# A change to a kernel

A Trainium2 kernel in Tile. Each change is traced through the code before it is run; then its result is given, and at the end why.

## The reference

~~~python
import jax, jax.numpy as jnp
from jax import lax
import numpy as np
D_MODEL = 1024
BATCH = 1
SEQ = 1024
DEPTH = 2
HEAD_DIM = 64
GRID_W = 64
D_FOURIER = D_MODEL // 4
D_LRU = 3 * D_MODEL // 8
D_NA = D_MODEL - D_FOURIER - D_LRU
D_MIX = D_FOURIER + D_LRU + D_NA
N_FOURIER_GROUPS = D_FOURIER // HEAD_DIM
N_LRU_HEADS = D_LRU // HEAD_DIM
N_NA_HEADS = D_NA // HEAD_DIM
D_IN = D_FOURIER + 2 * D_LRU + 3 * D_NA
CONV_W = 4
CONV_PAD_LEFT = 2
CONV_PAD_RIGHT = CONV_W - 1 - CONV_PAD_LEFT
LRU_C = 8.0
NA_KH = 8
NA_KW = 16
D_FF = -(-(8 * D_MODEL) // (3 * 256)) * 256
N_MOD = 6
EPS = 1e-6
kernel_name = "hybrid_fnet_rglru_natten_encoder"
def rms_norm(x, g):
    xf = x.astype(jnp.float32)
    y = xf * lax.rsqrt(jnp.mean(xf * xf, axis=-1, keepdims=True) + EPS)
    return (y * g.astype(jnp.float32)).astype(x.dtype)
def modulate(h, shift, scale):
    return h * (1 + scale[:, None, :]) + shift[:, None, :]
def fourier_mix(u, w_map):
    B, S, _ = u.shape
    ug = u.astype(jnp.float32).reshape(B, S, N_FOURIER_GROUPS, HEAD_DIM)
    f = jnp.real(jnp.fft.fft2(ug, axes=(1, 3), norm="ortho")).astype(u.dtype)
    y = jnp.einsum('bsgd,gde->bsge', f, w_map)
    return y.reshape(B, S, D_FOURIER)
def centred_depthwise_conv(u, w, b):
    S = u.shape[1]
    up = jnp.pad(u, ((0, 0), (CONV_PAD_LEFT, CONV_PAD_RIGHT), (0, 0)))
    y = sum(w[k] * up[:, k:k + S, :] for k in range(CONV_W))
    return y + b
def _linear_recurrence_combine(left, right):
    a_l, b_l = left
    a_r, b_r = right
    return a_l * a_r, a_r * b_l + b_r
def rg_lru_direction(u, w_a, b_a, w_x, b_x, lam, reverse):
    B, S, _ = u.shape
    uh = u.reshape(B, S, N_LRU_HEADS, HEAD_DIM)
    ra = jnp.einsum('bshd,hde->bshe', uh, w_a).reshape(B, S, D_LRU) + b_a
    rx = jnp.einsum('bshd,hde->bshe', uh, w_x).reshape(B, S, D_LRU) + b_x
    r = jax.nn.sigmoid(ra.astype(jnp.float32))
    i = jax.nn.sigmoid(rx.astype(jnp.float32))
    log_a = -LRU_C * r * jax.nn.softplus(-lam.astype(jnp.float32))
    a = jnp.exp(log_a)
    bterm = jnp.sqrt(-jnp.expm1(2.0 * log_a)) * (i * u.astype(jnp.float32))
    _, h = lax.associative_scan(_linear_recurrence_combine, (a, bterm), axis=1, reverse=reverse)
    return h
def neighbourhood_attention(q, k, v, rpb):
    B, S, H, dh = q.shape
    rows = S // GRID_W
    kh = min(NA_KH, rows)
    kw = NA_KW
    qg = q.reshape(B, rows, GRID_W, H, dh) * (HEAD_DIM ** -0.5)
    kg = k.reshape(B, rows, GRID_W, H, dh)
    vg = v.reshape(B, rows, GRID_W, H, dh)
    row_start = jnp.clip(jnp.arange(rows) - kh // 2, 0, rows - kh)
    cols = jnp.arange(GRID_W)
    col_start = jnp.clip(cols - kw // 2, 0, GRID_W - kw)
    col_idx = col_start[:, None] + jnp.arange(kw)[None, :]
    dc = col_idx - cols[:, None] + (NA_KW - 1)
    bias_c = rpb[:, :, dc]
    def one_row(r):
        rs = row_start[r]
        k_band = lax.dynamic_slice_in_dim(kg, rs, kh, axis=1)
        v_band = lax.dynamic_slice_in_dim(vg, rs, kh, axis=1)
        k_win = k_band[:, :, col_idx]
        v_win = v_band[:, :, col_idx]
        q_row = lax.dynamic_index_in_dim(qg, r, axis=1, keepdims=False)
        s = jnp.einsum('bqhd,brqkhd->bhqrk', q_row, k_win)
        dr = rs + jnp.arange(kh) - r + (NA_KH - 1)
        bias = jnp.transpose(bias_c[:, dr], (0, 2, 1, 3))
        s = s.astype(jnp.float32) + bias.astype(jnp.float32)
        p = jax.nn.softmax(s.reshape(B, H, GRID_W, kh * kw), axis=-1)
        p = p.reshape(B, H, GRID_W, kh, kw).astype(v.dtype)
        return jnp.einsum('bhqrk,brqkhd->bqhd', p, v_win)
    out = lax.map(one_row, jnp.arange(rows, dtype=jnp.int32))
    return jnp.transpose(out, (1, 0, 2, 3, 4)).reshape(B, S, H * dh)
def setup_inputs(seed: int = 0) -> dict:
    key = jax.random.key(seed)
    ks = jax.random.split(key, 24)
    f32 = jnp.float32
    def nrm(k, shape, scale):
        return jax.random.normal(k, shape, f32) * scale
    u = jax.random.uniform(ks[12], (DEPTH, 2, D_LRU), f32, minval=0.9, maxval=0.999)
    s = u ** (1.0 / LRU_C)
    lam = jnp.log(s) - jnp.log1p(-s)
    return {
        "x": nrm(ks[0], (BATCH, SEQ, D_MODEL), 1.0),
        "c": nrm(ks[1], (BATCH, D_MODEL), 1.0),
        "w_ada": nrm(ks[2], (DEPTH, D_MODEL, N_MOD * D_MODEL), 0.5 * D_MODEL ** -0.5),
        "b_ada": nrm(ks[3], (DEPTH, N_MOD * D_MODEL), 0.02),
        "g_mix": 1.0 + nrm(ks[4], (DEPTH, D_MODEL), 0.02),
        "g_ffn": 1.0 + nrm(ks[5], (DEPTH, D_MODEL), 0.02),
        "w_in": nrm(ks[6], (DEPTH, D_MODEL, D_IN), D_MODEL ** -0.5),
        "w_fourier": nrm(ks[7], (DEPTH, N_FOURIER_GROUPS, HEAD_DIM, HEAD_DIM), HEAD_DIM ** -0.5),
        "conv_w": nrm(ks[8], (DEPTH, CONV_W, D_LRU), 0.5),
        "conv_b": nrm(ks[9], (DEPTH, D_LRU), 0.02),
        "lru_w_a": nrm(ks[10], (DEPTH, 2, N_LRU_HEADS, HEAD_DIM, HEAD_DIM), HEAD_DIM ** -0.5),
        "lru_b_a": nrm(ks[11], (DEPTH, 2, D_LRU), 0.02),
        "lru_w_x": nrm(ks[13], (DEPTH, 2, N_LRU_HEADS, HEAD_DIM, HEAD_DIM), HEAD_DIM ** -0.5),
        "lru_b_x": nrm(ks[14], (DEPTH, 2, D_LRU), 0.02),
        "lru_lambda": lam,
        "na_rpb": nrm(ks[15], (DEPTH, N_NA_HEADS, 2 * NA_KH - 1, 2 * NA_KW - 1), 0.1),
        "w_out": nrm(ks[16], (DEPTH, D_MIX, D_MODEL), D_MIX ** -0.5),
        "w_ffn_gate": nrm(ks[17], (DEPTH, D_MODEL, D_FF), D_MODEL ** -0.5),
        "w_ffn_up": nrm(ks[18], (DEPTH, D_MODEL, D_FF), D_MODEL ** -0.5),
        "w_ffn_down": nrm(ks[19], (DEPTH, D_FF, D_MODEL), D_FF ** -0.5),
        "g_final": 1.0 + nrm(ks[20], (D_MODEL,), 0.02),
    }
def reference(x, c, w_ada, b_ada, g_mix, g_ffn, w_in, w_fourier, conv_w, conv_b,
              lru_w_a, lru_b_a, lru_w_x, lru_b_x, lru_lambda, na_rpb, w_out,
              w_ffn_gate, w_ffn_up, w_ffn_down, g_final):
    B, S, _ = x.shape
    c_act = jax.nn.silu(c)
    o1 = D_FOURIER
    o2 = o1 + D_LRU
    o3 = o2 + D_LRU
    o4 = o3 + D_NA
    o5 = o4 + D_NA
    for l in range(DEPTH):
        mod = c_act @ w_ada[l] + b_ada[l]
        sh1, sc1, gt1, sh2, sc2, gt2 = jnp.split(mod, N_MOD, axis=-1)
        h = modulate(rms_norm(x, g_mix[l]), sh1, sc1)
        p = h @ w_in[l]
        p_f, p_x, p_g = p[..., :o1], p[..., o1:o2], p[..., o2:o3]
        q = p[..., o3:o4].reshape(B, S, N_NA_HEADS, HEAD_DIM)
        k = p[..., o4:o5].reshape(B, S, N_NA_HEADS, HEAD_DIM)
        v = p[..., o5:].reshape(B, S, N_NA_HEADS, HEAD_DIM)
        y_f = fourier_mix(p_f, w_fourier[l])
        u = centred_depthwise_conv(p_x, conv_w[l], conv_b[l])
        h_fwd = rg_lru_direction(u, lru_w_a[l, 0], lru_b_a[l, 0], lru_w_x[l, 0],
                                 lru_b_x[l, 0], lru_lambda[l, 0], reverse=False)
        h_bwd = rg_lru_direction(u, lru_w_a[l, 1], lru_b_a[l, 1], lru_w_x[l, 1],
                                 lru_b_x[l, 1], lru_lambda[l, 1], reverse=True)
        y_l = jax.nn.gelu(p_g) * (h_fwd + h_bwd).astype(p_g.dtype)
        y_n = neighbourhood_attention(q, k, v, na_rpb[l])
        y = jnp.concatenate([y_f, y_l, y_n], axis=-1) @ w_out[l]
        x = x + gt1[:, None, :] * y
        h = modulate(rms_norm(x, g_ffn[l]), sh2, sc2)
        f = (jax.nn.silu(h @ w_ffn_gate[l]) * (h @ w_ffn_up[l])) @ w_ffn_down[l]
        x = x + gt2[:, None, :] * f
    return rms_norm(x, g_final)
_drawn_inputs = setup_inputs
def setup_inputs(seed=0):
    import zlib
    import numpy as np
    out = dict(_drawn_inputs(seed))
    spreads = {}
    factors = {'g_mix': 4.521,
     'g_ffn': 7.461,
     'lru_b_a': 8.0,
     'lru_b_x': 8.0,
     'na_rpb': 8.0,
     'g_final': 2.909}
    for name, (base, spread) in spreads.items():
        noise = np.random.default_rng([zlib.crc32(name.encode()), seed]).standard_normal(out[name].shape)
        drawn = base * np.exp(spread * noise) if base else spread * noise
        out[name] = __import__('jax').numpy.asarray(drawn.astype(out[name].dtype))
    for name, factor in factors.items():
        out[name] = (out[name] * factor).astype(out[name].dtype)
    return out
~~~

## The kernel

This version passes the check below. Parts that the changes do not touch are left out, as marked.

~~~python
import numpy as np
import concourse.bass as bass
import concourse.tile as tile
from concourse import mybir
F32 = mybir.dt.float32
F32R = mybir.dt.float32r
AF = mybir.ActivationFunctionType
ALU = mybir.AluOpType
P = 128
S = 1024
D = 1024
HALF = 512
DEPTH = 2
GW = 64
ROWS = 16
NFF = 22
FF_GROUPS = [(0, 8), (8, 15), (15, 22)]
NEG = -1.0e30
EPS = 1e-6
U = 1024
CONST = 900
T_F, T_X, T_G, T_Q, T_K = 0, 2, 5, 8, 11
V_GMIX, V_GFFN, V_CW, V_CB, V_BA, V_BX, V_LAM, V_ADA, V_N = 0, 8, 16, 28, 31, 37, 43, 49, 97
NS = ((0, 512), (512, 512))
FILL = (0, 1, 0, 1, 1, 1, 1)
TAIL = ((0, 512), (512, 256), (768, 256))
class Ring:
    def __init__(self, items):
        self.items = list(items)
        self.i = 0
    def __call__(self):
        r = self.items[self.i % len(self.items)]
        self.i += 1
        return r
def key_pairs(rp):
    if rp < 2:
        return 0, 4
    if rp > 5:
        return 4, 4
    return rp - 2, 5
class Trunk:
    def __init__(self, tc, sb, ps, dr, I, out):
        self.tc, self.nc, self.I, self.out = tc, tc.nc, I, out
        self.FA = sb.tile([P, 15 * U + CONST], F32, name="plain")
        self.RA = sb.tile([P, 20 * U], F32R, name="rounded")
        self.PS = ps.tile([P, 8, 512], F32, name="psum")
        self.xs = dr.tile([8, P, S], F32, name="xspill")
        self.X0 = 0
        self.WR = Ring((8 + i) * U for i in range(3))
        self.T0 = 11 * U
        self.M0 = 13 * U
        self.cptr = 15 * U
        self.WH = Ring((16 + 2 * i) * U for i in range(2))
        self.TR = Ring(self.T0 + i * HALF for i in range(4))
        self.ps_all = Ring(range(8))
        self.ps_mm = Ring([0, 1])
        self.steps = None
        self.bgn = 0
    def f(self, off, n, p0=0, p1=P):
        return self.FA[p0:p1, off:off + n]
    def const(self, n):
        o = self.cptr
        self.cptr += n
        assert self.cptr <= 15 * U + CONST
        return o
    def bank(self, b, n=512, p0=0, p1=P):
        return self.PS[p0:p1, b, :n]
    def x(self, k, n):
        c0, w = n
        return self.f(self.X0 + k * U + c0, w)
    def y(self, j, c0=0, n=S, p0=0, p1=P):
        return self.f(self.X0 + j * U + c0, n, p0, p1)
    def h(self, k, n, lo):
        o = (8 * lo + k) * U + n[0]
        return self.RA[:, o:o + n[1]]
    def mm(self, out, lhsT, rhs, start, stop):
        self.nc.tensor.matmul(out=out, lhsT=lhsT, rhs=rhs, start=start, stop=stop)
    def mm3(self, out, lh, ll, rh, rl, start, stop):
        self.mm(out, lh, rh, start, False)
        self.mm(out, lh, rl, False, False)
        self.mm(out, ll, rh, False, stop)
    def act(self, out, in_, func, **kw):
        self.nc.scalar.activation(out=out, in_=in_, func=func, **kw)
    def tt(self, out, a, b, op):
        self.nc.vector.tensor_tensor(out=out, in0=a, in1=b, op=op)
    def stt(self, out, a, s, b, op0, op1):
        self.nc.vector.scalar_tensor_tensor(out=out, in0=a, scalar=s, in1=b, op0=op0, op1=op1)
    def ts(self, out, a, s1, op0, s2=None, op1=None):
        kw = {} if op1 is None else dict(op1=op1)
        self.nc.vector.tensor_scalar(out=out, in0=a, scalar1=s1, scalar2=s2, op0=op0, **kw)
    def split(self, src, hi, lo):
        self.act(hi, src, AF.Copy)
        self.tt(lo, src, hi.bitcast(F32), ALU.subtract)
    def w_load(self, src, n):
        def go():
            raw, o = self.f(self.WR(), n), self.WH()
            hi, lo = self.RA[:, o:o + n], self.RA[:, o + U:o + U + n]
            self.nc.sync.dma_start(out=raw, in_=src)
            self.split(raw, hi, lo)
            return hi, lo
        return go
    def fetch(self):
        self.nxt = next(self.stream, None)
        if self.nxt is not None:
            self.nxtw = self.nxt[0]()
    def pull(self):
        fn, w = self.nxt[1], self.nxtw
        self.fetch()
        self.bg(self.bgn)
        yield from fn(w)
    def run(self, njobs):
        for _ in range(njobs):
            for _ in self.pull():
                pass
    def run_with(self, njobs, side, every):
        i = 0
        for _ in range(njobs):
            for _ in self.pull():
                i += 1
                if i % every == 0:
                    next(side, None)
    def pieces(self, njobs):
        for _ in range(njobs):
            yield from self.pull()
    def setup(self):
        nc = self.nc
        self.vec = self.const(2 * V_N + 8)
        self.ident = self.const(P)
        self.ones = self.const(P)
        self.mod = [self.const(48) for _ in range(DEPTH)]
        self.coef = [self.const(16) for _ in range(DEPTH)]
        self.lam8 = [self.const(12) for _ in range(DEPTH)]
        self.tiny = self.const(36)
        self.st = Ring(self.const(4) for _ in range(12))
        nc.scalar.dma_start(out=self.f(self.T0 + 3 * U, U, 0, 1), in_=self.I["c"])
        nc.scalar.dma_start(out=self.f(self.vec, 2 * V_N + 8), in_=self.I["vecs"])
        nc.scalar.dma_start(out=self.f(self.ident, P), in_=self.I["ident"])
        nc.vector.memset(self.f(self.ones, P), 1.0)
        self.epsc = self.const(1)
        self.dg3 = self.const(P)
        nc.vector.memset(self.f(self.epsc, 1), EPS)
        for i in range(2):
            self.mm(self.bank(i), self.f(self.ones, P, 0, 1), self.f(self.T0 + 3 * U + i * HALF, HALF, 0, 1), True, True)
    def silu_c(self):
        self.act(self.f(self.M0, U).rearrange("p (a b) -> p a b", a=2), self.PS[:, 0:2, :], AF.Silu)
    def v(self, l, j, n=1):
        return self.f(self.vec + l * V_N + j, n)
    def softplus(self, l):
        lam = self.v(l, V_LAM, 6)
        t = [self.f(self.tiny + 6 * i, 6) for i in range(6)]
        o = self.lam8[l]
        self.ts(t[0], lam, -1.0, ALU.mult)
        self.tt(t[1], lam, t[0], ALU.max)
        self.act(t[2], t[1], AF.Exp, scale=-1.0)
        self.ts(t[3], t[2], 2.0, ALU.add)
        self.nc.vector.reciprocal(out=t[3], in_=t[3])
        self.tt(t[2], t[2], t[3], ALU.mult)
        self.tt(t[3], t[2], t[2], ALU.mult)
        self.ts(t[4], t[3], 1.0 / 19, ALU.mult, 1.0 / 17, ALU.add)
        for q in (15, 13, 11, 9, 7, 5, 3, 1):
            self.tt(t[4], t[4], t[3], ALU.mult)
            self.ts(t[4], t[4], 1.0 / q, ALU.add)
        self.tt(t[4], t[4], t[2], ALU.mult)
        self.ts(t[0], t[0], 0.0, ALU.max)
        self.stt(t[4], t[4], 2.0, t[0], ALU.mult, ALU.add)
        self.ts(self.f(o, 6), t[4], 8.0, ALU.mult)
        self.ts(self.f(o + 6, 6), t[4], -8.0, ALU.mult)
    def mod_coef(self, l, which):
        sc = self.f(self.mod[l] + (8 if which == 0 else 32), 8)
        g = self.v(l, V_GMIX if which == 0 else V_GFFN, 8)
        self.stt(self.f(self.coef[l] + 8 * which, 8), sc, 1.0, g, ALU.add, ALU.mult)
    def matvec(self, raw, l, col):
        self.nc.vector.tensor_tensor_reduce(out=raw, in0=raw, in1=self.f(self.M0, U), op0=ALU.mult, op1=ALU.add,
                                            scale=1.0, scalar=0.0, accum_out=self.f(self.mod[l] + col, 1))
    def mod_steps(self, seq):
        raw = self.f(self.M0 + U, U)
        todo = [(l, c, j) for l, c in seq for j in range(8 * c, 8 * c + 8)]
        for i, (l, c, j) in enumerate(todo):
            self.nc.sync.dma_start(out=raw, in_=self.I["ada"][l, j])
            yield
            self.matvec(raw, l, j)
            if j % 8 == 7:
                m = self.f(self.mod[l] + 8 * c, 8)
                self.tt(m, m, self.v(l, V_ADA + 8 * c, 8), ALU.add)
    def bg(self, n):
        for _ in range(n):
            if self.steps is not None and next(self.steps, 0) == 0:
                self.steps = None
    def bg_all(self):
        while self.steps is not None:
            self.bg(1)
    def sumsq(self, n, k, acc, s, eng):
        if k == 0:
            self.act(acc, self.x(k, n), AF.Square)
        else:
            self.act(s, self.x(k, n), AF.Square)
            eng.tensor_tensor(out=acc, in0=acc, in1=s, op=ALU.add)
    def rstd(self, n, acc, ss, bank, eng=None):
        for k in range(8):
            self.sumsq(n, k, acc, ss[k % 2], eng or self.nc.vector)
        yield
        self.rstd_end(n, acc, bank)
    def rstd_end(self, n, acc, bank):
        b = self.bank(bank, n[1])
        self.mm(b, self.f(self.ones, P), acc, True, True)
        self.act(acc, b, AF.Sqrt, scale=1.0 / D, bias=self.f(self.epsc, 1))
        self.nc.vector.reciprocal(out=acc, in_=acc)
    def h_tile(self, l, which, n, k, t, rs, eng=None):
        (eng or self.nc.vector).tensor_tensor(out=t, in0=self.x(k, n), in1=rs, op=ALU.mult)
        self.h_mod(l, which, n, k, t)
    def h_mod(self, l, which, n, k, t):
        hi, lo = self.h(k, n, 0), self.h(k, n, 1)
        kw = dict(scale=self.f(self.coef[l] + 8 * which + k, 1), bias=self.f(self.mod[l] + 24 * which + k, 1))
        self.act(hi, t, AF.Identity, **kw)
        self.act(t, t, AF.Identity, **kw)
        self.tt(lo, t, hi.bitcast(F32), ALU.subtract)
    def norm(self, l, which, n, bank, eng=None):
        acc = self.f(self.T0 + n[0], HALF)
        ts = [self.f(self.T0 + HALF * i, HALF) for i in (2, 3)]
        yield from self.rstd(n, acc, ts, bank, eng)
        for k in range(8):
            self.h_tile(l, which, n, k, ts[k % 2], acc, eng)
        yield
    def proj(self, w, n, bank, evac):
        b = self.bank(bank)
        for k in range(8):
            c = slice(k * P, k * P + P)
            self.mm3(b, w[0][:, c], w[1][:, c], self.h(k, n, 0), self.h(k, n, 1), k == 0, k == 7)
            if k == 7:
                evac(b)
            yield
    def jobs(self):
        for l in range(DEPTH):
            yield from self.mix_jobs(l)
            yield from self.ffn_jobs(l)
    def w_in_job(self, l, t, ns, banks, evac):
        def fn(w):
            for n in ns:
                yield from self.proj(w, n, banks(), lambda b, n=n: evac(t, n, b))
        return self.w_load(self.I["w_in"][l, t], U), fn
    def mix_jobs(self, l):
        job = lambda t, ns: self.w_in_job(l, t, ns, self.ps_mm, self.evac_tile)
        if l:
            for n in NS:
                for t in (T_X, T_X + 1, T_X + 2, T_G):
                    yield job(t, (n,))
            for t in (T_G + 1, T_G + 2):
                yield job(t, NS)
        for t in (T_F, T_F + 1)[l == 0:]:
            yield job(t, NS)
        yield from self.v_jobs(l)
        qk = lambda t, s, bk: self.w_in_job(l, t, NS, bk, self.qk_evac(s))
        yield qk(T_Q, 0.125, self.ps_mm)
        yield from self.dft_jobs(l)
        yield qk(T_K, 1.0, self.ps_mm)
        for pr in (1, 2):
            yield qk(T_Q + pr, 0.125, Ring([0]))
            yield qk(T_K + pr, 1.0, Ring([0]))
        yield from self.w_out_jobs(l)
    def evac_tile(self, t, n, b):
        j = t if t < T_X else (t + 3 if t < T_G else t - 3)
        self.act(self.y(j, *n), b, AF.Copy)
    def start(self):
        nc, l = self.nc, 0
        A, B = NS
        xq = iter([(n, k) for n in NS for k in range(8)])
        def load_x(cnt):
            for _ in range(cnt):
                n, k = next(xq)
                nc.sync.dma_start(out=self.x(k, n), in_=self.I["xT"][k, :, n[0]:n[0] + n[1]])
        tiles = (T_X, T_X + 1, T_X + 2, T_G, T_G + 1, T_G + 2, T_F)
        NT = len(tiles)
        NW = NT * P
        with self.tc.tile_pool(name="start", bufs=1) as pool:
            WT = pool.tile([P, 12 * NW], F32R, name="startw")
            AT = pool.tile([P, 5 * U], F32, name="starta")
            raws = Ring([AT[:, i * U:(i + 1) * U] for i in range(5)] + [self.f(self.M0 + U, U)])
            wts = []
            acc, accb = [self.f(self.T0 + HALF * i, HALF) for i in range(2)]
            ts = [self.f(self.T0 + HALF * i, HALF) for i in (2, 3)]
            tb = [AT[:, i * HALF:(i + 1) * HALF] for i in range(4)]
            b1 = self.f(self.tiny, 8)
            def fetch(k):
                rs = [raws() for _ in range(2)]
                for i in range(2):
                    nc.sync.dma_start(out=rs[i], in_=self.I["ada"][0, 8 * (1 - i) + k])
                raw = self.f(self.WR(), NW)
                nc.sync.dma_start(out=raw, in_=self.I["w_in0"][k])
                return rs, raw
            def prep(k, rs, raw):
                if k < 2:
                    o = self.WH.items[k]
                    hi, lo = self.RA[:, o:o + NW], self.RA[:, o + NW:o + 2 * NW]
                else:
                    o = (k - 2) * 2 * NW
                    hi, lo = WT[:, o:o + NW], WT[:, o + NW:o + 2 * NW]
                wts.append((hi, lo))
                self.matvec(rs[0], 0, 8 + k)
                self.matvec(rs[1], 0, k)
                self.stt(self.f(self.coef[0] + k, 1), self.f(self.mod[0] + 8 + k, 1), b1[:, k:k + 1],
                         self.v(0, V_GMIX + k, 1), ALU.add, ALU.mult)
                m = self.f(self.mod[0] + k, 1)
                self.tt(m, m, self.v(0, V_ADA + k, 1), ALU.add)
                if k == 0:
                    self.rstd_end(A, acc, 7)
                self.split(raw, hi, lo)
            def prods(n, k, i, b):
                hi, lo = wts[k]
                c = slice(i * P, i * P + P)
                self.mm3(self.bank(b), hi[:, c], lo[:, c], self.h(k, n, 0), self.h(k, n, 1), k == 0, k == 7)
                if k == 7:
                    self.evac_tile(tiles[i], n, self.bank(b))
            with self.tc.manual_schedule(engines={mybir.EngineType.DVE, mybir.EngineType.Activation,
                                                  mybir.EngineType.Pool}):
                load_x(8)
                for q in range(8):
                    self.sumsq(A, q, acc, ts[q % 2], nc.vector)
                    if q == 3:
                        self.silu_c()
                self.ts(b1, self.v(0, V_ADA + 8, 8), 1.0, ALU.add)
                got = [fetch(0), fetch(1), fetch(2)]
                load_x(4)
                for k in range(10):
                    if k < 8:
                        prep(k, *got[k])
                        if k < 5:
                            got.append(fetch(k + 3))
                        if k == 0:
                            load_x(4)
                        self.h_tile(0, 0, A, k, ts[k % 2], acc, nc.gpsimd if k else nc.vector)
                    if 3 <= k < 7:
                        for q in (2 * k - 6, 2 * k - 5):
                            self.sumsq(B, q, accb, ts[q % 2], nc.gpsimd)
                    if k >= 2:
                        if k == 9:
                            for q in range(3):
                                self.h_tile(0, 0, B, q, tb[q % 4], accb, nc.gpsimd)
                        for i in range(NT):
                            prods(A, k - 2, i, i)
                        if k == 7:
                            self.rstd_end(B, accb, 7)
                for q in range(3, 8):
                    self.h_tile(0, 0, B, q, tb[q % 4], accb, nc.gpsimd)
            self.steps = self.mod_steps([(0, 2), (0, 4), (0, 3)])
            for k in range(8):
                for i in range(2):
                    prods(B, k, i, (7, 0)[i])
            self.softplus(0)
            self.softplus(1)
            for i in range(2, NT - 2):
                for k in range(8):
                    prods(B, k, i, i - 1)
            for k in range(8):
                if k == 2:
                    self.fetch()
                for i in range(NT - 2, NT):
                    prods(B, k, i, i - 1)
    def lru_conv(self, l, j):
        px = self.y(5 + j)
        u = self.f(self.T0 + (j % 2) * U, S)
        cw = lambda k: self.v(l, V_CW + k * 3 + j, 1)
        self.act(u, px, AF.Identity, scale=cw(2), bias=self.v(l, V_CB + j, 1))
        for k, s in ((0, -2), (1, -1), (3, 1)):
            a, b = max(0, -s), S - max(0, s)
            self.stt(u[:, a:b], px[:, a + s:b + s], cw(k), u[:, a:b], ALU.mult, ALU.add)
        return u
    def lru(self, l, RT, FT):
        nc = self.nc
        R = lambda i, c0, n: RT[:, i * U + c0:i * U + c0 + n]
        F = lambda i: FT[:, i * U:(i + 1) * U]
        banks = Ring([2, 4])
        for j in range(3):
            u = self.lru_conv(l, j)
            raw = self.f(self.WR(), HALF)
            nc.sync.dma_start(out=raw, in_=self.I["lru_w"][l, j])
            self.split(raw, R(2, 0, HALF), R(2, HALF, HALF))
            self.split(u, R(0, 0, S), R(1, 0, S))
            yield
            for d in range(2):
                for q in range(2):
                    b0 = banks()
                    w = (2 * d + q) * P
                    for n in NS:
                        self.mm3(self.bank(b0 + n[0] // HALF), R(2, w, P), R(2, HALF + w, P),
                                 R(0, *n), R(1, *n), True, True)
                    self.act(F(2 * d + q).rearrange("p (a b) -> p a b", a=2), self.PS[:, b0:b0 + 2, :], AF.Sigmoid,
                             bias=self.v(l, (V_BX if q else V_BA) + 3 * d + j, 1))
                    if d == 0 or q == 0:
                        yield
            for d in range(2):
                nc.gpsimd.tensor_tensor(out=F(2 * d + 1), in0=F(2 * d + 1), in1=u, op=ALU.mult)
            for d in range(2):
                self.act(F(4 + d), F(2 * d), AF.Tanh, scale=self.f(self.lam8[l] + 3 * d + j, 1))
            for d in range(2):
                self.act(F(2 * d), F(2 * d), AF.Exp, scale=self.f(self.lam8[l] + 6 + 3 * d + j, 1))
            sq = F(6)
            for d in range(2):
                self.act(sq, F(2 * d), AF.Square)
                self.stt(F(4 + d), sq, 1.0, F(4 + d), ALU.add, ALU.mult)
            for d in range(2):
                self.act(F(4 + d), F(4 + d), AF.Sqrt)
            for d in range(2):
                a, i, t = F(2 * d), F(2 * d + 1), F(4 + d)
                self.tt(i, i, t, ALU.mult)
                if d:
                    a, i, t = a[:, ::-1], i[:, ::-1], t[:, ::-1]
                nc.vector.tensor_tensor_scan(out=t, data0=a, data1=i, initial=0.0, op0=ALU.mult, op1=ALU.add)
            self.tt(self.y(5 + j), F(4), F(5), ALU.add)
    def lru_end(self):
        for j in range(3):
            self.act(self.y(2 + j), self.y(2 + j), AF.Gelu_apprx_tanh)
            self.tt(self.y(2 + j), self.y(2 + j), self.y(5 + j), ALU.mult)
    def v_jobs(self, l):
        banks = [6, 7, 0, 1]
        for n in NS:
            for kp in range(4):
                def fn(w, n=n, kp=kp):
                    for kk in range(2):
                        k = 2 * kp + kk
                        o = slice(kk * 384, kk * 384 + 384)
                        for c in range(4):
                            cc = slice(c * P, c * P + P)
                            self.mm3(self.bank(banks[c], 384), self.h(k, n, 0)[:, cc], self.h(k, n, 1)[:, cc],
                                     w[0][:, o], w[1][:, o], k == 0, k == 7)
                            if k == 7:
                                v0 = (4 * (n[0] // HALF) + c) * 768
                                self.split(self.bank(banks[c], 384), self.V[:, v0:v0 + 384],
                                           self.V[:, v0 + 384:v0 + 768])
                            yield
                yield self.w_load(self.I["wv"][l, kp], 768), fn
    def fourier_z(self, l, ZT, CT, pool):
        nc = self.nc
        self.ZT = ZT
# ... lines 434 to 436 left out
        nc.scalar.dma_start(out=self.f(cs, 2 * P), in_=self.I["chan"])
        nc.gpsimd.dma_start(out=alt, in_=self.I["alt"])
        self.fst = [self.st() for _ in range(2)]
        bds = []
        for t in range(2):
# ... lines 442 to 444 left out
            bd = cs + 256 * (1 + t)
            bds.append(bd)
            nc.vector.memset(self.f(bd, 2 * P), 0.0)
            ue, uo = self.f(self.T0 + t * U, HALF), self.f(self.T0 + t * U + HALF, HALF)
            nc.vector.tensor_copy(out=ue[:, 0:1], in_=u[:, 0:1])
            nc.vector.memset(uo[:, 0:1], 0.0)
            rev = u[:, S - 1:HALF:-1]
            self.tt(ue[:, 1:], u[:, 1:HALF], rev, ALU.add)
            self.tt(uo[:, 1:], u[:, 1:HALF], rev, ALU.subtract)
            st = self.fst[t]
            for i in range(2):
                nc.vector.tensor_reduce(out=self.f(st + i, 1), in_=u[:, i::2], axis=mybir.AxisListType.X,
                                        op=ALU.add)
            self.tt(self.f(st, 1), self.f(st, 1), self.f(st + 1, 1), ALU.subtract)
        yield
        for t in range(2):
            wf, bd = cs + 768 + 64 * t, bds[t]
            for i in range(2):
                self.mm(self.PS[:, 2 + t, i * 64:i * 64 + 64], self.f(cs + i * P, P), self.f(wf, 64), True, True)
            for i in range(2):
                for e in range(2):
                    p0, p1 = 64 * e, 64 * e + 64
                    nc.vector.tensor_copy(out=self.f(bd + i * P + 64 * e, 64, p0, p1),
                                          in_=self.PS[p0:p1, 2 + t, i * 64:i * 64 + 64])
        yield
        for t in range(2):
            u, bd, st = self.y(t), bds[t], self.fst[t]
            for i in range(2):
                w = self.f(self.T0 + t * U + i * HALF, HALF)
                b = 4 + i
                for c in range(4):
                    self.mm(self.PS[:, b, c * P:c * P + P], w[:, c * P:c * P + P],
                            self.f(bd + i * P, P), True, True)
                z = (2 * t + i) * U
                self.split(self.bank(b), ZT[:, z:z + HALF], ZT[:, z + HALF:z + U])
            b = 2 + t
            self.mm(self.PS[0:1, b, 0:P], u[:, HALF:HALF + 1], self.f(bd, P), True, True)
            self.mm(self.PS[:, b, P:P + 1], self.f(bd, P), self.f(st, 1), True, True)
            z5 = HALF + 2 * t * P
            self.split(self.PS[0:1, b, 0:P], CT[0:1, z5:z5 + P], CT[0:1, z5 + P:z5 + 2 * P])
            nc.vector.tensor_copy(out=self.f(st + 1, 1), in_=self.PS[:, b, P:P + 1])
            yield
    def dft_jobs(self, l):
        banks = [[4, 5], [6, 7]]
        for c in range(4):
            def fn(w, c=c):
                for t in range(2):
                    for i in range(2):
                        z, b = (2 * t + i) * U + c * P, self.bank(banks[t][i])
                        o = slice(i * HALF, i * HALF + HALF)
                        self.mm3(b, self.ZT[:, z:z + P], self.ZT[:, z + HALF:z + HALF + P], w[0][:, o], w[1][:, o],
                                 c == 0, c == 3 and i == 1)
                        yield
                    if c == 3:
                        A, B = [self.bank(x) for x in banks[t]]
                        z5, alt = HALF + 2 * t * P, self.CT[0:1, 0:HALF]
                        self.mm(A, self.CT[0:1, z5:z5 + P], alt, False, False)
                        self.mm(A, self.CT[0:1, z5 + P:z5 + 2 * P], alt, False, True)
                        y = self.y(t)
                        tmp = self.f(self.T0 + t * U, HALF)
                        self.act(tmp, B, AF.Copy)
                        self.tt(y[:, :HALF], A, tmp, ALU.subtract)
                        self.tt(y[:, S - 1:HALF:-1], A[:, 1:], tmp[:, 1:], ALU.add)
                        self.nc.vector.tensor_copy(out=y[:, HALF:HALF + 1], in_=self.f(self.fst[t] + 1, 1))
            yield self.w_load(self.I["dft"][c], U), fn
    def qk_evac(self, scale):
        st = {}
        def evac(t, n, b):
            if n[0] == 0:
                self.qk[t] = st[t] = self.QK()
            o = st[t] + n[0]
            hi, lo = self.QT[:, o:o + n[1]], self.QT[:, o + U:o + U + n[1]]
            self.act(hi, b, AF.Copy, scale=scale)
            self.stt(lo, b, scale, hi.bitcast(F32), ALU.mult, ALU.subtract)
        return evac
    def attention_setup(self, RT, FT):
        self.RT = RT
        self.PT = Ring(U * i for i in range(2))
        self.BI = Ring([self.T0, self.T0 + 1536])
        o = self.T0 + 3072
        self.pfree = [(FT[:, i * 640:(i + 1) * 640], self.f(o + 640 + i * P, P)) for i in range(3)]
        self.pfree.append((self.f(o, 640), self.f(self.dg3, P)))
        self.SB = Ring([2, 4])
        self.TB = Ring([6, 7])
        self.bias = {}
    def bias_load(self, l, head):
        if head < 6 and head not in self.bias:
            self.bias[head] = self.BI()
            self.nc.scalar.dma_start(out=self.f(self.bias[head], 1536), in_=self.I["bias"][l, head])
    def scores(self, head, rp):
        pr, hd = head // 2, head % 2
        p0, p1 = 64 * hd, 64 * hd + 64
        r = lambda o, n: self.QT[p0:p1, o:o + n]
        qo, ko = self.qk[T_Q + pr], self.qk[T_K + pr]
        kp0, nk = key_pairs(rp)
        b0 = self.SB()
        nn, w = (1, 512) if nk == 4 else (2, 320)
        q0 = rp * P
        for i in range(nn):
            k0 = kp0 * P + i * w
            self.mm3(self.PS[:, b0 + i, :w], r(qo + q0, P), r(qo + U + q0, P),
                     r(ko + k0, w), r(ko + U + k0, w), True, True)
        return self.PS[:, b0:b0 + nn, :w]
    def softmax(self, head, rp, sps):
        nc = self.nc
        kp0, nk = key_pairs(rp)
        off = 2 * kp0 - 2 * rp
        bo = self.bias[head] + ((off + 6) * GW if nk == 4 else (18 + off) * GW)
        n = nk * P
        slot = self.pfree.pop(0)
        pt, dg = slot[0][:, :n], slot[1]
        st = self.st()
        sc = lambda i: self.f(st + i, 1)
        a = 1 if nk == 4 else 2
        nc.vector.tensor_tensor_reduce(
            out=pt.rearrange("p (a b) -> p a b", a=a), in0=sps,
            in1=self.f(bo, n).rearrange("p (a b) -> p a b", a=a),
# ... lines 562 to 567 left out
    def transposes(self, units, kp):
        tb = self.TB()
        us = [i for i, u in enumerate(units) if u[0] <= kp < u[0] + u[1]]
        a, b = us[0] * P, (us[-1] + 1) * P
        for i in us:
            k0, nk, pt, dg, _ = units[i]
            self.mm(self.PS[:, tb, i * P:i * P + P], pt[:, (kp - k0) * P:(kp - k0 + 1) * P], dg, True, True)
        po = self.PT()
        ph, pl = self.RT[:, po:po + b - a], self.RT[:, po + HALF:po + HALF + b - a]
        self.split(self.PS[:, tb, a:b], ph, pl)
        return a, b, ph, pl
# ... lines 579 to 636 left out
    def mix(self, l, nb):
# ... lines 638 to 640 left out
        with tc.tile_pool(name=f"v{l}", bufs=1) as vp:
            self.V = vp.tile([P, 6 * U], F32R, name=f"v{l}")
            with tc.tile_pool(name=f"lru{l}", bufs=1) as pool:
                RT = pool.tile([P, 3 * U], F32R, name=f"lr{l}")
                FT = pool.tile([P, 7 * U], F32, name=f"lf{l}")
# ... lines 646 to 663 left out
            with tc.tile_pool(name=f"qk{l}", bufs=1) as qp:
                self.QT = qp.tile([P, 6 * U], F32R, name=f"qk{l}")
                self.QK = Ring(2 * U * i for i in range(3))
                self.qk = {}
                with tc.tile_pool(name=f"fo{l}", bufs=1) as pool:
                    fz = self.fourier_z(l, pool.tile([P, 4 * U], F32R, name=f"fz{l}"), self.QT[:, 4 * U:5 * U], pool)
# ... lines 670 to 680 left out
                with tc.tile_pool(name=f"at{l}", bufs=1) as pool:
                    self.attention_setup(pool.tile([P, 2 * U], F32R, name=f"ar{l}"),
                                         pool.tile([P, 2 * U], F32, name=f"af{l}"))
# ... lines 684 to 689 left out
        def take(g, n):
            for _ in range(n):
                if next(g, 0) == 0:
                    pass
        def drain(g):
            for _ in g:
                pass
# ... lines 697 to 720 left out
    def y_split(self, j):
        self.split(self.y(j), self.RA[:, j * U:(j + 1) * U], self.RA[:, (8 + j) * U:(9 + j) * U])
    def x_load(self, l, m):
        src = self.I["xT"] if l == 0 else self.xs
        self.nc.gpsimd.dma_start(out=self.f(self.X0 + m * U, U), in_=src[m])
    def add_x(self, l, m, n, b, mod):
        self.stt(self.x(m, n), b, self.f(self.mod[l] + mod + m, 1), self.x(m, n), ALU.mult, ALU.add)
    def w_out_part(self, l, m, n, k0, k1, banks):
        def fn(w):
            b = self.bank(banks())
            for k in range(k0, k1):
                c = slice((k - k0) * P, (k - k0 + 1) * P)
                self.mm3(b, w[0][:, c], w[1][:, c], self.h(k, n, 0), self.h(k, n, 1), k == k0, k == k1 - 1)
                if k == k1 - 1:
                    self.add_x(l, m, n, b, 16)
                yield
        return self.w_load(self.I["w_out"][l, m, :, k0 * P:k1 * P], (k1 - k0) * P), fn
    def w_out_jobs(self, l):
        A, B = NS
# ... lines 740 to 744 left out
        def fn(w):
            for m, n in [(m, A) for m in range(7)] + [(0, B), (1, B)]:
                b = self.bank(self.ps_all())
                c = slice(m * P, m * P + P)
                self.mm3(b, w[0][:, c], w[1][:, c], self.h(7, n, 0), self.h(7, n, 1), True, True)
                self.add_x(l, m, n, b, 16)
                yield
# ... lines 752 to 754 left out
    def w_out(self, l):
        A, B = NS
# ... lines 757 to 771 left out
        def gate(w):
            for n in ns:
                def ev(b, n=n):
                    gs[n] = b
                yield from self.proj(w, n, self.ps_all(), ev)
        def up(w):
            for n in ns:
                def ev(b, n=n):
                    t = self.f(self.TR(), HALF)
                    self.act(t, gs[n], AF.Silu)
                    self.tt(t, b, t, ALU.mult)
                    o = 2 * i * U + n[0]
                    self.split(t, self.A[:, o:o + HALF], self.A[:, o + U:o + U + HALF])
                yield from self.proj(w, n, self.ps_all(), ev)
# ... lines 786 to 860 left out
    def final(self, n, i):
        w = n[1]
        acc = self.f(self.T0 + n[0], w)
        ss = [self.f(self.T0 + U + (2 * i + j) * 256 if w == 256 else self.T0 + U + j * HALF, w) for j in range(2)]
        yield from self.rstd(n, acc, ss, self.ps_all())
        for k in range(8):
            self.stt(self.x(k, n), self.x(k, n), self.f(self.vec + 2 * V_N + k, 1), acc, ALU.mult, ALU.mult)
            (self.nc.sync if i == len(TAIL) - 1 else self.nc.gpsimd).dma_start(
                out=self.out[k, :, n[0]:n[0] + w], in_=self.x(k, n))
        yield
    def main(self):
        self.setup()
        self.stream = self.jobs()
        nb = None
        for l in range(DEPTH):
            self.mix(l, nb)
            nb = self.w_out(l)
            with self.tc.tile_pool(name=f"ff{l}", bufs=1) as pool:
                self.A = pool.tile([P, 16 * U], F32R, name=f"a{l}")
                nb = self.ffn(l, nb)
def hybrid_trunk_kernel(tc, I, out):
    with tc.tile_pool(name="sb", bufs=1) as sb, \
            tc.tile_pool(name="ps", bufs=1, space=bass.MemoryType.PSUM) as ps, \
            tc.tile_pool(name="dr", bufs=1, space=bass.MemoryType.DRAM) as dr:
        with tc.manual_schedule(engines={mybir.EngineType.PE}):
            Trunk(tc, sb, ps, dr, I, out).main()
def _constants():
    n = np.arange(512)
    ang = 2.0 * np.pi * ((n[:, None] * n[None, :]) % 1024) / 1024.0
    dft = np.concatenate([np.cos(ang), np.sin(ang)], 1).astype(np.float32).reshape(4, 128, 1024)
    d = np.arange(64)
    a6 = 2.0 * np.pi * ((d[:, None] * d[None, :]) % 64) / 64.0
    chan = np.zeros((128, 256), np.float32)
    for i, t in enumerate((np.cos(a6), np.sin(a6))):
        for e in range(2):
            chan[64 * e:64 * e + 64, 128 * i + 64 * e:128 * i + 64 * e + 64] = t / 256.0
    alt = np.where(np.arange(512) % 2 == 0, 1.0, -1.0).astype(np.float32)[None]
    return dict(dft=dft, chan=chan, alt=alt, ident=np.eye(128, dtype=np.float32))
# ... lines 899 to 913 left out
def _tiles(w, nt):
    w = w.reshape(w.shape[0], 8, 128, nt, 128)
    return w.transpose(0, 3, 2, 1, 4).reshape(w.shape[0], nt, 128, 1024)
def _layout(i):
    a = {k: np.asarray(v) for k, v in i.items()}
    L = DEPTH
# ... lines 920 to 942 left out
        w_in0=np.concatenate([w_in[0, :, 256:1024], w_in[0, :, :128]], -1).reshape(8, 128, 896),
# ... lines 944 to 955 left out
def kernel(**inputs):
# ... lines 957 to 959 left out
    arrays, I = {}, {}
    for name, a in _layout(inputs).items():
        a = np.ascontiguousarray(a)
        arrays[f"in_{name}"] = a
        I[name] = nc.dram_tensor(f"in_{name}", a.shape, mybir.dt.from_np(a.dtype), kind="ExternalInput").ap()
    out = nc.dram_tensor("out_0", (8, 128, S), F32, kind="ExternalOutput").ap()
# ... lines 966 to 970 left out
~~~

## The check

Each version is built for the chip and then run in the instruction-level simulator with its race detector on. The run must end, and the outputs must be finite and agree with the reference within bounds. A version can fail by a data race, a semaphore race, a deadlock, NaN or inf, wrong values, a read of memory that it has not written, or a refusal by the build. The simulator fills memory that was never written with NaN and refuses most reads of bytes that still belong to an earlier tile. Tile gives a tile its slot at its first write; tiles of one tag take their slots in the order in which the code first writes them, while other ready work may be reordered; a deadlock over slots is found when the kernel is built.

## Change 1, to the kernel above

~~~diff
--- before.py
+++ after.py
@@ -139,10 +139,12 @@
         self.epsc = self.const(1)
         self.dg3 = self.const(P)
         nc.vector.memset(self.f(self.epsc, 1), EPS)
+        row = self.f(self.T0 + 3 * U, U, 0, 1)
+        self.act(row, row, AF.Silu)
         for i in range(2):
-            self.mm(self.bank(i), self.f(self.ones, P, 0, 1), self.f(self.T0 + 3 * U + i * HALF, HALF, 0, 1), True, True)
-    def silu_c(self):
-        self.act(self.f(self.M0, U).rearrange("p (a b) -> p a b", a=2), self.PS[:, 0:2, :], AF.Silu)
+            self.mm(self.bank(i), self.f(self.ones, P, 0, 1), row[:, i * HALF:(i + 1) * HALF], True, True)
+    def spread_c(self):
+        self.nc.vector.tensor_copy(out=self.f(self.M0, U).rearrange("p (a b) -> p a b", a=2), in_=self.PS[:, 0:2, :])
     def v(self, l, j, n=1):
         return self.f(self.vec + l * V_N + j, n)
     def softplus(self, l):
@@ -195,9 +197,9 @@
         else:
             self.act(s, self.x(k, n), AF.Square)
             eng.tensor_tensor(out=acc, in0=acc, in1=s, op=ALU.add)
-    def rstd(self, n, acc, ss, bank, eng=None):
+    def rstd(self, n, acc, ss, bank):
         for k in range(8):
-            self.sumsq(n, k, acc, ss[k % 2], eng or self.nc.vector)
+            self.sumsq(n, k, acc, ss[k % 2], self.nc.vector)
         yield
         self.rstd_end(n, acc, bank)
     def rstd_end(self, n, acc, bank):
@@ -205,21 +207,21 @@
         self.mm(b, self.f(self.ones, P), acc, True, True)
         self.act(acc, b, AF.Sqrt, scale=1.0 / D, bias=self.f(self.epsc, 1))
         self.nc.vector.reciprocal(out=acc, in_=acc)
-    def h_tile(self, l, which, n, k, t, rs, eng=None):
-        (eng or self.nc.vector).tensor_tensor(out=t, in0=self.x(k, n), in1=rs, op=ALU.mult)
-        self.h_mod(l, which, n, k, t)
-    def h_mod(self, l, which, n, k, t):
+    def h_tile(self, l, which, n, k, t, rs):
+        self.tt(t, self.x(k, n), rs, ALU.mult)
+        self.h_act(l, which, n, k, t)()
+    def h_act(self, l, which, n, k, t):
         hi, lo = self.h(k, n, 0), self.h(k, n, 1)
         kw = dict(scale=self.f(self.coef[l] + 8 * which + k, 1), bias=self.f(self.mod[l] + 24 * which + k, 1))
         self.act(hi, t, AF.Identity, **kw)
         self.act(t, t, AF.Identity, **kw)
-        self.tt(lo, t, hi.bitcast(F32), ALU.subtract)
-    def norm(self, l, which, n, bank, eng=None):
+        return lambda: self.tt(lo, t, hi.bitcast(F32), ALU.subtract)
+    def norm(self, l, which, n, bank):
         acc = self.f(self.T0 + n[0], HALF)
         ts = [self.f(self.T0 + HALF * i, HALF) for i in (2, 3)]
-        yield from self.rstd(n, acc, ts, bank, eng)
+        yield from self.rstd(n, acc, ts, bank)
         for k in range(8):
-            self.h_tile(l, which, n, k, ts[k % 2], acc, eng)
+            self.h_tile(l, which, n, k, ts[k % 2], acc)
         yield
     def proj(self, w, n, bank, evac):
         b = self.bank(bank)
@@ -273,21 +275,22 @@
         NW = NT * P
         with self.tc.tile_pool(name="start", bufs=1) as pool:
             WT = pool.tile([P, 12 * NW], F32R, name="startw")
-            AT = pool.tile([P, 5 * U], F32, name="starta")
+            AT = pool.tile([P, 5 * U + HALF], F32, name="starta")
             raws = Ring([AT[:, i * U:(i + 1) * U] for i in range(5)] + [self.f(self.M0 + U, U)])
+            sq = AT[:, 5 * U:5 * U + HALF]
             wts = []
             acc, accb = [self.f(self.T0 + HALF * i, HALF) for i in range(2)]
             ts = [self.f(self.T0 + HALF * i, HALF) for i in (2, 3)]
             tb = [AT[:, i * HALF:(i + 1) * HALF] for i in range(4)]
             b1 = self.f(self.tiny, 8)
             def fetch(k):
+                raw = self.f(self.WR(), NW)
+                nc.sync.dma_start(out=raw, in_=self.I["w_in0"][k])
                 rs = [raws() for _ in range(2)]
                 for i in range(2):
                     nc.sync.dma_start(out=rs[i], in_=self.I["ada"][0, 8 * (1 - i) + k])
-                raw = self.f(self.WR(), NW)
-                nc.sync.dma_start(out=raw, in_=self.I["w_in0"][k])
                 return rs, raw
-            def prep(k, rs, raw):
+            def split_w(k):
                 if k < 2:
                     o = self.WH.items[k]
                     hi, lo = self.RA[:, o:o + NW], self.RA[:, o + NW:o + 2 * NW]
@@ -295,15 +298,17 @@
                     o = (k - 2) * 2 * NW
                     hi, lo = WT[:, o:o + NW], WT[:, o + NW:o + 2 * NW]
                 wts.append((hi, lo))
+                self.split(got[k][1], hi, lo)
+            def coef(k):
+                rs = got[k][0]
                 self.matvec(rs[0], 0, 8 + k)
                 self.matvec(rs[1], 0, k)
                 self.stt(self.f(self.coef[0] + k, 1), self.f(self.mod[0] + 8 + k, 1), b1[:, k:k + 1],
                          self.v(0, V_GMIX + k, 1), ALU.add, ALU.mult)
                 m = self.f(self.mod[0] + k, 1)
                 self.tt(m, m, self.v(0, V_ADA + k, 1), ALU.add)
-                if k == 0:
-                    self.rstd_end(A, acc, 7)
-                self.split(raw, hi, lo)
+            def mult(n, k, t, rs, eng):
+                eng.tensor_tensor(out=t, in0=self.x(k, n), in1=rs, op=ALU.mult)
             def prods(n, k, i, b):
                 hi, lo = wts[k]
                 c = slice(i * P, i * P + P)
@@ -313,34 +318,46 @@
             with self.tc.manual_schedule(engines={mybir.EngineType.DVE, mybir.EngineType.Activation,
                                                   mybir.EngineType.Pool}):
                 load_x(8)
+                got = [fetch(0), fetch(1)]
+                load_x(4)
+                got.append(fetch(2))
+                load_x(4)
                 for q in range(8):
                     self.sumsq(A, q, acc, ts[q % 2], nc.vector)
                     if q == 3:
-                        self.silu_c()
+                        self.spread_c()
                 self.ts(b1, self.v(0, V_ADA + 8, 8), 1.0, ALU.add)
-                got = [fetch(0), fetch(1), fetch(2)]
-                load_x(4)
+                split_w(0)
+                coef(0)
+                self.rstd_end(A, acc, 7)
+                mult(A, 0, ts[0], acc, nc.vector)
                 for k in range(10):
+                    if k < 7:
+                        mult(A, k + 1, ts[(k + 1) % 2], acc, nc.gpsimd)
                     if k < 8:
-                        prep(k, *got[k])
+                        lo = self.h_act(0, 0, A, k, ts[k % 2])
+                        if k < 7:
+                            split_w(k + 1)
+                        lo()
                         if k < 5:
                             got.append(fetch(k + 3))
-                        if k == 0:
-                            load_x(4)
-                        self.h_tile(0, 0, A, k, ts[k % 2], acc, nc.gpsimd if k else nc.vector)
-                    if 3 <= k < 7:
-                        for q in (2 * k - 6, 2 * k - 5):
-                            self.sumsq(B, q, accb, ts[q % 2], nc.gpsimd)
+                        if k < 7:
+                            coef(k + 1)
+                    if 2 <= k < 6:
+                        for q in (2 * k - 4, 2 * k - 3):
+                            self.sumsq(B, q, accb, sq, nc.gpsimd)
+                    if k == 9:
+                        for q in range(3):
+                            mult(B, q, tb[q % 4], accb, nc.gpsimd)
+                            self.h_act(0, 0, B, q, tb[q % 4])()
                     if k >= 2:
-                        if k == 9:
-                            for q in range(3):
-                                self.h_tile(0, 0, B, q, tb[q % 4], accb, nc.gpsimd)
                         for i in range(NT):
                             prods(A, k - 2, i, i)
-                        if k == 7:
-                            self.rstd_end(B, accb, 7)
+                    if k == 7:
+                        self.rstd_end(B, accb, 7)
                 for q in range(3, 8):
-                    self.h_tile(0, 0, B, q, tb[q % 4], accb, nc.gpsimd)
+                    mult(B, q, tb[q % 4], accb, nc.gpsimd)
+                    self.h_act(0, 0, B, q, tb[q % 4])()
             self.steps = self.mod_steps([(0, 2), (0, 4), (0, 3)])
             for k in range(8):
                 for i in range(2):
~~~

### Trace

1. The diff, in order.
 - `setup`: `act(row, row, Silu)` on FA partition 0, columns 14U..15U; the two broadcasts into banks 0 and 1 read `row`.
 - `silu_c` becomes `spread_c`, a VectorE copy of `PS[:, 0:2, :]` into M0 (13U..14U).
 - `rstd`, `norm`, `h_tile` lose `eng`.
 - `h_mod` becomes `h_act`, which returns the `lo` subtract as a closure.
 - `start`: AT grows by HALF, and `sq` is AT[5U:5U+512].
 - `fetch` issues the weight DMA first.
 - `prep` splits into `split_w` and `coef`; `mult` is new.
 - Loads move before the sums of squares.
 - The loop is pipelined one `k` ahead, and sums for B start at k=2 instead of 3.
 - The B multiplies of k=9 become `mult` plus `h_act`.

2. Is the silu still on all partitions? `c` is loaded by `nc.scalar.dma_start` into the row, `act(row, row, AF.Silu)` rewrites it elementwise, and ones[0:1].T @ row gives each partition 1.0·silu(c). M0 holds broadcast(silu(c)), which equals silu(broadcast(c)). The in-place activation has identical input and output addresses. Banks 0 and 1 are each one 512-column fp32 output with start True. Mathematically unchanged.

3. Is `spread_c` legal? The input is PSUM fp32 [128, 2, 512], the only tensor input; the output is SBUF fp32 of 1024 columns viewed (2, 512). The Trainium skill's PSUM page lets VectorE read PSUM. It comes at q == 3, before `coef(0)` reads M0 and before `prods(A, 0, 0, 0)` rewrites bank 0. Both the reader and the writer are recorded accesses of tracked tiles, so the later matmul waits.

4. Space. FA is (15360 + 900)·4 = 65040 B, RA 20480·4 = 81920 B, WT 12·896·4 = 43008 B, AT (5120 + 512)·4 = 22528 B. The sum is 212496 B. The Trainium skill's SBUF page gives 224 − 16, about 208 KiB. The margin is about 300 B; padding FA to a multiple of 32 adds 16 B. A second measure: during the FFN the passing kernel holds FA, RA and `self.A` of 16U = 65536 B, and WT + AT is 43008 + 22528 = 65536 B, the very same total. `start` therefore needs no more than a pool size that already builds.

5. Does a DMA now overwrite live data, since fetches are issued earlier?
 - WR slots are 8U, 9U, 10U; fetches 0, 1, 2 take one each. x uses 0..8U. No overlap.
 - `raws` has six entries: fetch 0 takes AT0, AT1; fetch 1 takes AT2, AT3; fetch 2 takes AT4 and FA 14U..15U, which is `row`. The matmuls reading `row` are earlier in program order, so the DMA carries a WAR dependency on them. PE reaches those matmuls after the silu only, and neither needs fetch 2. No cycle.

6. Refill order in the loop.
 - k=0: `split_w(1)`, then fetch(3) into 8U and AT0, AT1. Their readers `split_w(0)` and `coef(0)` were written before the loop.
 - k=1: `split_w(2)`, fetch(4) into 9U and AT2, AT3; readers `split_w(1)` and `coef(1)` belong to k=0.
 - k=2: fetch(5) into 10U, AT4 and 14U; readers `split_w(2)`, `coef(2)` belong to k=1.
 - k=4: fetch(7) into 9U (readers at k=3) and AT2, AT3 (reader `coef(4)` at k=3).
 - k=6: `split_w(7)` and `coef(7)` use got[7], appended at k=4.
 Each overwrite follows its reader in program order, so the values are right and the waits point backwards.

7. `wts` order: `split_w(0)` before the loop, then k+1 at each k up to 6, giving indices 0..7. At k the products use `wts[k-2]`, long present. For k ≥ 2 the WT offset is (k−2)·1792; the last ends at 6·1792 = 10752 = 12·896, the full width of WT. The first two lie at RA 16U and 18U, 1792 columns each, inside 2048. Exact fit.

8. The `ts` buffers. Before the loop `mult(A, 0, ts[0])`. At k=0 `mult(A, 1, ts[1])`, then `h_act` on ts[0]: `hi` from t, then t in place, then after `split_w(1)` comes `lo()`, reading ts[0]. At k=1 `mult(A, 2, ts[0])` is written after that `lo()`. At k=6 `mult(A, 7, ts[1])`; at k=7 `h_act` reads ts[1]. Could the B sums destroy a pre-multiplied ts, as ts[(k+1)%2] is live at that point? They now use `sq` in AT, which no `raws` or `tb` entry covers (0..5U and 0..2U). That question is why `sq` matters, and the new buffer settles it. q = 2k−4, 2k−3 for k = 2..5 gives 0..7, all eight; q=0 initialises `accb`.

9. Does `h_act` read coefficients before they exist? `coef(0)` precedes the loop and `coef(k+1)` is written in trip k, before the `h_act` of trip k+1. `b1` is set before `coef(0)`. `coef` uses raw mod+8+k with b1 = bias + 1 times g, and adds the bias to mod+k afterwards, as before. `rstd_end(A)` now comes after `coef(0)`, ahead of the first `mult`; it depends only on `acc`. Complete.

10. B phase. `rstd_end(B, accb, 7)` at k=7 uses bank 7, while A products use banks 0..6. Its input finished at k=5. At k=9 `mult(B, q, tb[q])` writes AT 0..1.5U, last read by `coef(6)` at k=5. `evac_tile` of A at k=9 writes the A halves of y, whose x(A) readers ended at k=6; B halves are intact until the later `prods(B, 7, ..)`. For q=4 tb[0] returns after `h_act(B, 0)()` has been called. RA B columns differ from A columns.

11. Fixed queue orders on PE, DVE, Activation and Pool follow program order here, and every dependency found points backwards, SP DMAs included. A deadlock would need a forward edge; steps 5 to 10 show none. On Pool, consecutive multiplies and adds keep each partition in its own core, so the GPSIMD page's cross-core stale read does not arise. In `start` Pool touches SBUF only: x, acc, ts, accb, sq, tb.

12. Removed names: printed callers of `rstd` (`norm`, `final`) pass no `eng`. Calls to `norm`, `h_tile` or `h_mod` in the left-out `mix`, `w_out` and `ffn` lines are not visible, so no verdict rests on them.

13. Weighing. No fault was found in order, data or space. The riskiest new access is the early `mult(A, k + 1, ts[(k + 1) % 2], ...)` held across the B sums; `self.sumsq(B, q, accb, sq, nc.gpsimd)` keeps those sums out of ts. The tight space total equals one the kernel already uses. The forecast is a pass, with residual doubt about unseen callers.

Verdict before the run: it passes the check (chance of passing: 90 in 100).

### Result

The version passed the check.

## Why change 1 passed

A near version gave wrong values:

~~~text
output 0 (1, 1024, 1024): relative error 8.678e-01 (under 2e-2 is asked for); farthest at (0, 484, 600): 11.509540557861328 for -11.705972671508789
~~~

From that version to this one:

~~~diff
--- before.py
+++ after.py
@@ -276,7 +276,7 @@
         with self.tc.tile_pool(name="start", bufs=1) as pool:
             WT = pool.tile([P, 12 * NW], F32R, name="startw")
-            AT = pool.tile([P, 5 * U], F32, name="starta")
-            raws = Ring([AT[:, i * U:(i + 1) * U] for i in range(4)] + [self.f(self.M0 + U, U)])
-            sq = [AT[:, 4 * U + i * HALF:4 * U + (i + 1) * HALF] for i in range(2)]
+            AT = pool.tile([P, 5 * U + HALF], F32, name="starta")
+            raws = Ring([AT[:, i * U:(i + 1) * U] for i in range(5)] + [self.f(self.M0 + U, U)])
+            sq = AT[:, 5 * U:5 * U + HALF]
             wts = []
             acc, accb = [self.f(self.T0 + HALF * i, HALF) for i in range(2)]
@@ -346,5 +346,5 @@
                     if 2 <= k < 6:
                         for q in (2 * k - 4, 2 * k - 3):
-                            self.sumsq(B, q, accb, sq[q % 2], nc.gpsimd)
+                            self.sumsq(B, q, accb, sq, nc.gpsimd)
                     if k == 9:
                         for q in range(3):
~~~

The change keeps the prefetch depth of the kernel before it, which already wrote three fetches before `prep(0, ...)` and `fetch(k + 3)` before `prep(k + 1, ...)`. Here `got.append(fetch(2))` is written before `coef(0)`, and inside the loop `got.append(fetch(k + 3))` stands before `coef(k + 1)`. Three fetches of two `ada` rows are therefore unread at once, which needs six row slots. The line that supplies them, which the change leaves as it was, is `raws = Ring([AT[:, i * U:(i + 1) * U] for i in range(5)] + [self.f(self.M0 + U, U)])`; `sq` lies in the extra `HALF` and takes no slot from the ring.

The near version had five slots, because its `sq` buffers took the place of AT4. Fetch 0 took AT0 and AT1, fetch 1 took AT2 and AT3, and fetch 2 took FA 14U and then AT0 again. So `ada[0, 2]` replaced `ada[0, 8]` before `matvec(rs[0], 0, 8 + k)` ran for k = 0. Fetch 3 then put its second row in AT2 before `coef(1)`, and so on: scale columns 8 to 13 came from wrong rows. `matvec` also writes its product in place, so the fetch that shared the slot later read a product for its shift column.

By the code, the overwrite is ordered after the first DMA and before the reader. That fits finite wrong values (relative error 8.678e-01) with no race reported. The other differing line, two `sq` halves against one, changes only a scratch buffer and does not affect values.

On a chip. No chip run of this version is shown, and a pass in the simulator leaves that open.

The trace in hindsight. Step 6 decided it: with six entries it traced the refills of k=0, 1, 2 and 4 to readers written earlier, including AT2 and AT3 for fetch(7) after `coef(4)`. Step 5 placed the first three fetches in six distinct slots. Neither said that six is the exact minimum, and step 13 named the multiplies held in `ts` as the riskiest access; the near run shows the depth of `raws` was the tighter point. The result settles the space total of step 4 (212496 B) and the unseen callers of step 12.

To carry over. When a prefetch is moved, or a buffer is taken out of its ring for another use, count the buffers unread at that point in program order, before the first trip and inside the loop, and compare with the ring's length; a hand-made ring that is one short gives ordered, finite, wrong values.
